# A change to a kernel

A Trainium2 kernel in raw Bass. Each change is traced through the code before it is run; then its result is given, and at the end why.

## The inputs

From the reference program:

~~~python
D_MODEL = 1024
BATCH = 1
SEQ = 256
DEPTH = 2
HEAD_DIM = 64
DIL_PAIRS = ((128, 1), (512, 4), (2048, 16))
N_DIL_GROUPS = len(DIL_PAIRS)
DIL_HEADS_PER_GROUP = 4
DIL_HEADS = N_DIL_GROUPS * DIL_HEADS_PER_GROUP
SB_HEADS = 4
DIL_WIDTH = DIL_HEADS * HEAD_DIM
SB_WIDTH = SB_HEADS * HEAD_DIM
DIL_OUT_WIDTH = DIL_HEADS_PER_GROUP * HEAD_DIM
N_BRANCHES = 2
IN_COLS = 3 * DIL_WIDTH + 3 * SB_WIDTH + N_BRANCHES * D_MODEL
D_FF = 2816
CONV_WIDTH = 3
ROPE_THETA = 500000.0
ROPE_DIM = HEAD_DIM // 4
Q_BLOCK = 128
NORM_EPS = 1e-5
MAX_POS_OFFSET = 4096
MASK_VALUE = -1e30
CHUNK = 64
N_MEM = 256
EPS = 1e-6
NEG_INF = -1e30
H_A = 8
DH_A = 64
D_LAT = 128
H_IDX = 8
DH_IDX = 64
TOPK_MAX = 256
H_B = 4
DH_B = 64
H_C = 16
H_C_KV = 2
G_C = H_C // H_C_KV
DH_C = 64
WINDOW = 128
WIN_CHUNKS = WINDOW // CHUNK
BAND = (WIN_CHUNKS + 1) * CHUNK
H_X = 4
DH_X = 64
D_FF_2 = 4 * D_MODEL
N_BUCKETS = 32
MAX_DIST = 1024
H_BIAS = H_A + H_B + H_C
N_EVEN = (DEPTH + 1) // 2
N_ODD = DEPTH // 2
def setup_inputs(seed=0):
    out = dict(first_inputs(seed))
    for name, value in second_inputs(seed + 1).items():
        if name != "x":
            out[name + "_2"] = value
    return out
def setup_inputs(seed=0):
    import zlib
    import numpy as np
    out = dict(_drawn_inputs(seed))
    spreads = {}
    factors = {'od_sinks_2': 8.0}
    for name, (base, spread) in spreads.items():
        noise = np.random.default_rng([zlib.crc32(name.encode()), seed]).standard_normal(out[name].shape)
        drawn = base * np.exp(spread * noise) if base else spread * noise
        out[name] = __import__('jax').numpy.asarray(drawn.astype(out[name].dtype))
    for name, factor in factors.items():
        out[name] = (out[name] * factor).astype(out[name].dtype)
    return out
~~~

## The kernel

This version passes the check below. Parts that the changes do not touch are left out, as marked.

~~~python
from contextlib import ExitStack
import concourse.bass as bass
import numpy as np
from concourse import mybir
F32 = mybir.dt.float32
F32R = mybir.dt.float32r
BF16 = mybir.dt.bfloat16
I32 = mybir.dt.int32
ALU = mybir.AluOpType
ACT = mybir.ActivationFunctionType
AX = mybir.AxisListType
P = 128
TT = 2
SEQ = TT * P
D = 1024
KD = D // P
DEPTH = 2
HD = 64
DIL = (1, 4, 16)
DIL_WINDOW = (128, 512, 2048)
NG, HG = 3, 4
# ... lines 22 to 32 left out
HA, HB, HC, HX = 8, 4, 16, 4
# ... lines 34 to 55 left out
WIDE_LAG, PAIR_LAG = 2, 2
# ... lines 57 to 69 left out
C_ID, C_ONE, C_TRI, C_SBM, C_ADM, C_HOT, C_INV = 0, 128, 256, 384, 768, 1024, 1536
C_COLS = 1544
M_COLS = 3 * P + 3 * SEQ
# ... lines 73 to 76 left out
def shape_constants():
# ... lines 78 to 96 left out
    for qt in range(TT):
        nk = P * (qt + 1)
# ... lines 99 to 104 left out
class Plan:
    def __init__(self):
        self.chunks = []
        self.jobs = {}
        self.landed = []
        self.slot_total = [0] * RAW
        self.groups = {}
        self.by_number = []
# ... lines 113 to 121 left out
        self.jobs[key] = ids
    def group(self, key, mode):
        self.n_act += mode in ("act", "split")
        self.n_dve += mode in ("dve", "split")
        self.groups[key] = len(self.by_number)
        self.by_number.append((mode, self.n_act, self.n_dve))
def build_network(nc, a, out):
    plan = Plan()
    def rows(w, k0, kc, c0, n):
        return w[k0 * P:(k0 + kc) * P, c0:c0 + n].rearrange("(k p) n -> p k n", p=P)
    def wide(w, c0, n, ks=(0, KD // 2)):
        return [(KD // 2, n, [(0, n, rows(w, k, KD // 2, c0, n))]) for k in ks]
    def tall(w, r0, k):
        return [(2, D, [(0, D, rows(w, r0 // P + j, 2, 0, D))]) for j in range(0, k, 2)]
    plan.group("gains", "act")
    for l in range(DEPTH):
        w = a["w_in"][l]
        for g in range(4):
            plan.group(("x1", l, g), "split")
        if l == 0:
            plan.group("conv", "act")
            plan.group("bias", "act")
        for j in range(QKV1 // 512):
            plan.job(("in1", l, j), wide(w, 512 * j, 512))
        for i in range(NGC):
            plan.job(("gate", l, i), [(KD, GC, [(0, GC, rows(w, 0, KD, QKV1 + GC * i, GC))])])
# ... lines 148 to 154 stand in the diff
            plan.group(("mix", l, g), "split")
        for j in range(2):
            plan.job(("out1", l, j), wide(a["w_out"][l], 512 * j, 512))
        for g in range(4):
            plan.group(("xf", l, g), "split")
        def up(b):
            w = a["w_up"][l]
            plan.job(("up", l, b), [(KD, FB, [(0, FB, rows(w, 0, KD, c0 + b * FB, FB))]) for c0 in (0, FF1)])
# ... lines 163 to 198 left out
        for tt in range(TT):
            plan.group(("ox", l, tt), "split")
        plan.job(("wo", l), tall(a["xa_wo_2"][l], 0, 2))
        for tt in range(TT):
# ... lines 203 to 224 left out
    GAINS_AT = 8 * (FF1 // P)
# ... lines 226 to 231 left out
    with ExitStack() as ctx:
        def sb(name, shape, dt=F32):
            return ctx.enter_context(nc.sbuf_tensor(name, shape, dt))
        def sem(name):
            return ctx.enter_context(nc.semaphore(name))
# ... lines 237 to 243 left out
        mhi = sb("mhi", [P, KD, SEQ], F32R)
        mlo = sb("mlo", [P, KD, SEQ], F32R)
        proj = sb("proj", [P, TT, QKV1])
# ... lines 247 to 249 left out
        o_nat = sb("o_nat", [P, TT, D])
# ... lines 251 to 260 left out
        den = sb("den", [P, TT, 16])
        rden = sb("rden", [P, TT, 16])
        low = sb("low", [P, TT, 16])
        ps = ctx.enter_context(nc.psum_tensor("ps", [P, 8, 512], F32))
        band_dram = nc.dram_tensor("band", [NBIAS, BAND_SKEW * (PITCH + 1) + PITCH], F32, kind="Internal").ap()
        ident = cst[:, C_ID:C_ID + P]
# ... lines 267 to 270 left out
        dil_mask = region[:, 6144:6144 + M_COLS]
# ... lines 272 to 322 left out
        pe_grp = sem("pe_grp")
        grp_act = sem("grp_act")
        grp_dve = sem("grp_dve")
# ... lines 326 to 345 left out
        at_e = sem("at_e")
        at_x = sem("at_x")
        at_joint = sem("at_joint")
        at_ya = sem("at_ya")
# ... lines 350 to 355 stand in the diff
        sb_keep = sem("sb_keep")
        sb_sum = sem("sb_sum")
# ... lines 358 to 364 stand in the diff
        a_low = sem("a_low")
        b_low = sem("b_low")
        m_low = sem("m_low")
        a_sum = sem("a_sum")
# ... lines 369 to 395 left out
        def yb(tt, c):
            return 2 * tt + c % 2
        def in2_banks(l, p):
            late = (((4, (6, 2)), (5, (7, 3))), ((1, (1, 6)), (2, (7, 3))))[l % 2]
            return dict(late).get(p, (yb(0, p), yb(1, p)))
# ... lines 401 to 404 left out
        def unit(qt, slot, w, parts, bias, pv, o_bank, o_col, sel_mask=None):
            return dict(qt=qt, slot=slot, w=w, parts=parts, bias=bias, pv=pv, o_bank=o_bank, o_col=o_col, sel=sel_mask)
        def half(i):
            return 64 * (i % 2)
        def dilated_units():
            us = []
            for qt in range(TT):
                nk = P * (qt + 1)
                for h in range(HG):
                    parts, pv = [], []
                    for g in range(NG):
                        i = g * HG + h
                        b = half(i)
# ... lines 418 to 424 stand in the diff
            return unit(qt, slot, nk, [(0, nk, q(qt), k(nk))], bias(qt, nk), [v(s) for s in range(nk // P)], *o(qt),
                        sel[:, (0, P)[qt]:(0, P)[qt] + nk] if masked else None)
        def out_at(col):
            return lambda qt: ((6, 2)[qt] + col // 512, col % 512)
# ... lines 429 to 432 left out
        def band_of(h):
            return lambda qt, nk: band[:, h, SEQ - nk:SEQ]
        def even_heads():
            hs = []
            for i in range(2 * HB):
                b = half(i)
                hs.append((lambda qt, i=i, b=b: qT[b:b + 64, i // 2, qt * P:qt * P + P],
                           lambda nk, i=i, b=b: qT[b:b + 64, 4 + i // 2, 0:nk], causal, band_of(HA + i // 2),
                           lambda s, i=i: proj[:, s, 2248 + P * (i // 2):2248 + P * (i // 2) + P], i, out_at(P * (i // 2)), False))
            return hs
        def dsa_heads():
            hs = []
            for i in range(HA):
                b = half(i)
                hs.append((lambda qt, i=i, b=b: qT[b:b + 64, 8 + i // 2, qt * P:qt * P + P],
                           lambda nk, i=i, b=b: qT[b:b + 64, 12 + i // 2, 0:nk], causal, band_of(i),
                           lambda s, i=i: proj[:, s, HD * i:HD * i + HD], 2 * HB + i, out_beside(HD * i), True))
            return hs
        def odd_heads():
            hs = []
            for i in range(HC):
                b, kv = half(i), i // 8
                hs.append((lambda qt, i=i, b=b: qT[b:b + 64, i // 2, qt * P:qt * P + P],
                           lambda nk, kv=kv, b=b: qT[b:b + 64, 8 + kv, 0:nk], causal, band_of(i),
                           lambda s, kv=kv: proj[:, s, 1152 + HD * kv:1152 + HD * kv + HD], i, out_at(HD * i), False))
            return hs
        def cross_heads():
            hs = []
            for i in range(HX):
                b = half(i)
                hs.append((lambda qt, i=i, b=b: qT[b:b + 64, i // 2, qt * P:qt * P + P],
                           lambda nk, i=i, b=b: qT[b:b + 64, 2 + i // 2, 0:nk], lambda qt: SEQ, lambda qt, nk: None,
# ... lines 465 to 477 left out
        first_unit, n_units = {}, 0
        units_of = {}
        for k, us in stages:
# ... lines 481 to 488 left out
        for k, us in stages:
# ... lines 490 to 499 left out
        def wait_copied(eng, u):
            by, n = copied_by[u]
            eng.wait_ge(at_yd if by == "dve" else at_ya, n)
# ... lines 503 to 511 left out
        def wait_product(eng, key, tt, c=1):
            if c == 0 and key in by_columns:
                eng.wait_ge(cols_out, TT * by_columns.index(key) + tt + 1)
# ... lines 515 to 521 left out
        def gate_bank(l, c):
            return 9 - plan.groups["y1", l, "b"] % 2 - 4 if c in (1, 3) else 7
# ... lines 524 to 535 left out
        def evs_act2(l, what, j=0):
            base = 12 * DEPTH
            for i in range(l):
                base += 2 * (-(-(EV_COLS if i % 2 == 0 else OD_COLS) // 512) + 2)
# ... lines 540 to 546 stand in the diff
        o_counts = {k: 2 * (i + 1) for i, k in enumerate(order)}
        rs_count, total = {}, 0
# ... lines 549 to 554 stand in the diff
            return work[:, 1536 + 384 * h:1536 + 384 * (h + 1)]
        def sbz(h):
            return work[:, 384 * h:384 * (h + 1)]
        def kdup2(tt, kv):
# ... lines 559 to 579 left out
        def values_of(u, d, pair=False):
            if d["wide"]:
                at = 3072 + 768 * (u % 2)
                return work[:, at:at + d["w"]]
            at = 3072 + 512 * (u // 2 % 3)
            if pair:
                return work[:, at:at + pair_width(d)]
            at += d["w"] * (u % 2)
            return work[:, at:at + d["w"]]
# ... lines 589 to 605 left out
        def _(sp):
# ... lines 607 to 614 left out
            for n in range(1, NCH):
                kc, cols, srcs = plan.chunks[n]
                if n == RAW:
# ... lines 618 to 624 left out
                    sp.dma_start(gain_rows[16:17, :], a["norm_final"].unsqueeze(0)).then_inc(rows_in, 16)
# ... lines 626 to 631 left out
                for c0, w, src in srcs:
                    sp.dma_start(dst[:, :, c0:c0 + w], src).then_inc(landed[n % RAW], 16)
# ... lines 634 to 642 left out
        def _(pool):
# ... lines 644 to 658 left out
            def band_store():
                pool.dma_start(bass.AP(band_dram.tensor, 0, [[line, NBIAS], [PITCH + 1, BAND_SKEW], [1, PITCH]]),
                               band_rows.unsqueeze(1).to_broadcast([NBIAS, BAND_SKEW, PITCH])).then_inc(band_out, 16)
            def band_load(h0, n, i):
# ... lines 663 to 668 stand in the diff
                    pool.dma_start(dil_mask, a["masks"]).then_inc(mask_in, 16)
                    pool.dma_start(gate_bias, a["b_gate"][0].partition_broadcast(P)).then_inc(bgate_in, 16)
                    pool.wait_ge(grp_act, plan.by_number[plan.groups["bias"]][1])
# ... lines 672 to 679 stand in the diff
                    pool.dma_start(o_nat[:], a["mem_2"][0].rearrange("(t p) d -> p t d", p=P)).then_inc(mem_in, 16)
                    pool.wait_ge(mixed, 4 * DEPTH)
                row = rstd_row.unsqueeze(1).to_broadcast([P, 2, SEQ])
                pool.wait_ge(row_ready, row_at("xf", l))
                for b in range(NFB):
# ... lines 685 to 688 left out
                    nc.gpsimd.tensor_tensor(two(up_as), two(up_a), row, ALU.mult).then_inc(a_scaled, 1)
# ... lines 690 to 698 left out
            pool.dma_start(sub_col, a["ev_b_subln_2"][0].unsqueeze(1), allow_slow_non_contiguous=True).then_inc(misc_in, 16)
# ... lines 700 to 707 left out
            for l in range(DEPTH):
# ... lines 709 to 712 left out
                if l % 2 == 0:
                    root(("ckv", l), 2)
                    parts = [[o_nat[:, qt, c0:c0 + 512].rearrange("p (h d) -> p h d", d=P) for c0 in (512, 0)] for qt in range(TT)]
# ... lines 716 to 722 left out
                    for qt, (o, t) in enumerate(parts):
                        nc.gpsimd.tensor_tensor(o, o, r[:, qt].unsqueeze(2).to_broadcast([P, HB, P]), ALU.mult).then_inc(diff_ready, 1)
# ... lines 725 to 747 left out
        def _(pe):
            def half_chunk(n, h, hi, lo, k0, outs, first, final, stream=None, at=(0, 0), middle=None):
                kc, cols, _ = plan.chunks[n]
                kh, m = kc // 2, 2 * n + h
                if stream:
                    place = stream["place"]((k0 + (h + 1) * kh - 1) // 2)
                    stream["need"](place)
                pe.wait_ge(lo_done, m + 1)
                wh = whi[:, m % HL, 0:kh * cols].rearrange("p (k n) -> p k n", k=kh)
                wl = wlo[:, m % HL, 0:kh * cols].rearrange("p (k n) -> p k n", k=kh)
                for tt in range(TT):
                    rows_ = slice(tt * P, tt * P + P)
                    for k in range(kh):
                        kx = k0 + h * kh + k
                        for c0, w, bank in outs[tt]:
                            o = ps[:, bank, at[tt]:at[tt] + w]
                            nc.tensor.matmul(o, hi[:, kx, rows_], wh[:, k, c0:c0 + w], start=first and h == 0 and k == 0 and (tt == 0 or at[1] == 0),
                                             stop=False)
                        for c0, w, bank in outs[tt]:
                            o = ps[:, bank, at[tt]:at[tt] + w]
                            nc.tensor.matmul(o, hi[:, kx, rows_], wl[:, k, c0:c0 + w], start=False, stop=False)
                        for c0, w, bank in outs[tt]:
                            o = ps[:, bank, at[tt]:at[tt] + w]
                            mm = nc.tensor.matmul(o, lo[:, kx, rows_], wh[:, k, c0:c0 + w], start=False,
                                                  stop=final and h == 1 and k == kh - 1 and (tt == 1 or at[1] == 0))
                    mm.then_inc(pe_out, 1)
                    if middle and tt == 0:
                        middle()
                if stream:
                    stream["turn_to"](place + stream["ahead"])
            def turned_half(n, h, bank0, stream=None):
# ... lines 779 to 787 left out
                for k0 in range(0, kh, step):
                    if stream and k0:
                        stream["need"](place(2 * h + 1))
                    for f in range(2):
# ... lines 792 to 796 left out
                        for k in range(k0, k0 + step):
                            kx = kh * h + k
                            mm = nc.tensor.matmul(top, wl[:, k, w], act2[:, kx, 0], start=False, stop=kx == KD - 1)
# ... lines 800 to 818 left out
            def column_chunk(n, hi, lo, k0, bank, first, inside=None):
                for c in range(2):
                    for h in range(2):
# ... lines 822 to 825 left out
                        for tt in range(TT):
# ... lines 827 to 830 left out
                            mm = nc.tensor.matmul(o, xl, wh, start=False, stop=h == 1)
# ... lines 832 to 837 left out
            def tile_chunk(n, hi, lo, k0, bank):
                for tt in range(TT):
                    for c in range(2):
                        o = ps[:, bank(tt, c), :]
                        for h in range(2):
# ... lines 843 to 849 left out
                            mm = nc.tensor.matmul(o, xl, wh, start=False, stop=h == 1)
# ... lines 851 to 869 left out
            def group_bank(key):
                back = 4 if key[0] == "xm" else 2
                t = plan.groups[key]
                if t >= back:
                    mode, na, nd = plan.by_number[t - back]
                    if mode == "act":
                        pe.wait_ge(grp_act, na)
                    else:
                        pe.wait_ge(grp_dve, nd)
                return ps[:, bank_of(key), :]
            def turn_blocks(key, srcs):
                bank = group_bank(key)
                for j, src in enumerate(srcs):
                    mm = nc.tensor.transpose(bank[:, j * P:j * P + P], src, ident)
                mm.then_inc(pe_grp, 1)
# ... lines 885 to 887 left out
            def stream(tag, l, src, ready, gs=(0, 1, 2, 3), spares=(0, 0, 0), ahead=2):
# ... lines 889 to 899 left out
                def need(i):
                    while waited[0] <= i:
# ... lines 902 to 904 left out
                        pe.wait_ge(grp_dve, plan.by_number[plan.groups[tag, l, gs[waited[0]]]][2])
# ... lines 906 to 909 left out
            def attention_steps(key):
                us, u0 = units_of[key], first_unit[key]
                wide_units = us[-1]["w"] > SEQ
                def scores(i):
                    pair = [(u0 + i + j, us[i + j]) for j in range(2)]
                    if pair[0][1]["deep"]:
                        if i >= 4:
                            pe.wait_ge(at_e, u0 + i - 2)
# ... lines 918 to 926 left out
                def turn(i):
                    u, d = u0 + i, us[i]
                    pe.wait_ge(at_e, u + 1)
# ... lines 930 to 932 left out
                    for b in range(d["w"] // P):
                        at = b * P
                        mm = nc.tensor.transpose(turned(u, d)[:, at:at + P], step_of(1536, u, d)[:, at:at + P], ident)
                    mm.then_inc(at_x, 1)
                def turn_joint(i):
# ... lines 938 to 941 left out
                    for b in range(d["w"] // P):
                        at = b * P
                        mm = nc.tensor.transpose(turned(u, d)[:, at:at + P], step_of(1536, u, d)[:, at:at + P], ident)
                    mm.then_inc(at_x, 2)
                def values(i):
                    u, d = u0 + i, us[i]
                    wait_copied(pe, u)
                    vw = d["pv"][0].shape[-1]
                    o = ps[:, d["o_bank"], d["o_col"]:d["o_col"] + vw]
# ... lines 951 to 956 stand in the diff
                    else:
                        turn(i)
                        turn(i + 1)
                def values_pair(i):
# ... lines 961 to 967 stand in the diff
                scores, turn, values = attention_steps(key)
                n = len(us)
                if wide_units:
                    for i in range(n + WIDE_LAG + 1):
                        if i < n and i % 2 == 0:
# ... lines 973 to 980 stand in the diff
                for i in range(0, n + 2 * PAIR_LAG + 2, 2):
                    if i < n:
                        scores(i)
                    if 2 * PAIR_LAG <= i < n + 2 * PAIR_LAG:
                        turn(i - 2 * PAIR_LAG)
                    if 2 * PAIR_LAG + 2 <= i:
                        values(i - 2 * PAIR_LAG - 2)
# ... lines 988 to 990 left out
            def memory_stream(l):
                return stream("mem", l, o_nat, lambda h: pe.wait_ge(mem_in, 16 * (l + 1)))
            def memory_half(l, which, h, bank, sm=None, middle=None):
                half_chunk(plan.jobs["kv", l, which][0], h, ahi, alo, 0, [[(0, 256, bank)], [(0, 256, bank)]], True, True, sm, (0, 256), middle)
# ... lines 995 to 999 left out
            for k in range(KD):
                mm = nc.tensor.transpose(bank[:, 2 * k:2 * k + 2], first_rows[:, k * P:k * P + P], ident[0:2, 0:2])
            mm.then_inc(pe_grp, 1)
            def turn_conv():
# ... lines 1004 to 1009 left out
                for k in range(KD):
                    mm = nc.tensor.transpose(bank[:, GAINS_AT + k * n:GAINS_AT + (k + 1) * n], gain_rows[:, k * P:k * P + P], ident[0:n, 0:n])
                mm.then_inc(pe_grp, 1)
                bank = group_bank("bias")
                nc.tensor.matmul(bank[0:NBIAS, :], work[0:NBUCKET, 3840:3840 + NBIAS], cst[0:NBUCKET, C_HOT:C_HOT + BAND_W],
                                 start=True, stop=True).then_inc(pe_grp, 1)
            sx = stream("x1", 0, x, lambda h: pe.wait_ge((x_in, x_rest_in)[h], 16), spares=(0, 6, 0))
            for l in range(DEPTH):
                def turn_qk(g):
                    c0 = 2 * P * g if g < 6 else 2304 + 2 * P * (g - 6)
# ... lines 1020 to 1042 left out
                pe.wait_ge(grp_act, plan.by_number[plan.groups["qk1", l, 7]][1])
                pe.wait_ge(grp_dve, plan.by_number[plan.groups["qk1", l, 6]][2])
                for h in range(HG):
                    b, blk = half(h), 12 + h // 2
# ... lines 1047 to 1051 left out
                for h in range(HG):
                    pe.wait_ge(sb_keep, HG * l + h + 1)
                    keep = sbk(h)
                    c = ps[:, h, 0:384]
                    nc.tensor.matmul(c[:, 0:P], tri, keep[:, 0:P], start=True, stop=True)
                    nc.tensor.matmul(c[:, P:SEQ], tri, keep[:, P:SEQ], start=True, stop=False)
# ... lines 1058 to 1081 stand in the diff
                    h = i - len(units_of["dil", l]) - PB_AT
# ... lines 1083 to 1094 stand in the diff
                sm["turn_to"](1)
                sf = stream("xf", l, x, x_half(x_count("mix", l)))
                wide_job(("out1", l, 0), mhi, mlo, [yb(0, 0), yb(1, 0)], stream=sm,
                         middles={1: lambda: sm["turn_to"](2)}, before={2: lambda: sm["turn_to"](3)})
                wide_job(("out1", l, 1), mhi, mlo, [yb(0, 1), yb(1, 1)], before={2: lambda: sf["turn_to"](1)})
# ... lines 1100 to 1107 left out
                def down(b):
                    pe.wait_ge(ulo, NFB * l + b + 1)
                    tall_job(("down", l, b), mhi, mlo, 2 * (b % 4), lambda tt, c: yb(tt, c), b == 0, b == NFB - 1,
# ... lines 1111 to 1127 left out
            for l in range(DEPTH):
# ... lines 1129 to 1134 left out
                order = IN2_ORDER[l % 2]
                def blocks_of(c0):
                    return [proj[:, tt, c0 + b * P:c0 + (b + 1) * P] for b in range(2) for tt in range(TT)]
                def taken(*k):
                    pe.wait_ge(grp_act, plan.by_number[plan.groups[(k[0], l) + k[1:]]][1])
                def even_group(k):
# ... lines 1141 to 1159 left out
                    elif k[0] == "idx":
                        qt, g = k[1:]
                        nk = causal(qt)
                        taken("ki")
                        bank = group_bank(key)
                        for i in range(2):
                            h = 4 * (g // 2) + g % 2 + 2 * i
                            b = half(h)
                            mm = nc.tensor.matmul(bank[:, i * SEQ:i * SEQ + nk], qiT[b:b + 64, h // 2, qt * P:qt * P + P],
                                                  kicT[b:b + 64, 0, 0:nk], start=True, stop=True)
                        mm.then_inc(pe_grp, 1)
                    elif k[0] == "ka":
# ... lines 1172 to 1174 left out
                        for b in range(2):
                            mm = nc.tensor.matmul(bank[:, b * SEQ:(b + 1) * SEQ], ukT[:, 2 * k[1] + b, :], kicT[:, 1, :], start=True, stop=True)
# ... lines 1177 to 1294 left out
                def first_up():
# ... lines 1296 to 1306 left out
                    for i, (tt, g) in enumerate(steps):
# ... lines 1308 to 1313 left out
                        for f in range(2):
# ... lines 1315 to 1319 left out
                            for k in (2 * g, 2 * g + 1):
                                mm = nc.tensor.matmul(top, wl[:, k % 4, w], act2[:, k, 0, rows_], start=False, stop=tt == 1 and k == KD - 1)
# ... lines 1322 to 1332 left out
                scores, turn, values = attention_steps(("cross", l))
# ... lines 1334 to 1374 left out
        def _(act):
# ... lines 1376 to 1381 left out
            def split_half(m_last):
                while n_split[0] <= min(m_last, 2 * NCH - 1):
                    m = n_split[0]
                    n, h = divmod(m, 2)
                    kc, cols, _ = plan.chunks[n]
# ... lines 1387 to 1404 left out
            def stream_hi(tag, l, hi, row=None, gs=range(4), col=None):
                for g in gs:
# ... lines 1407 to 1409 left out
                    if col is not None:
                        nc.scalar.activation(hi[:, 2 * g:2 * g + 2, :], two(bank), ACT.Copy, scale=col).then_inc(grp_act, 1)
                    elif row is None:
                        nc.scalar.copy(hi[:, 2 * g:2 * g + 2, :], two(bank)).then_inc(grp_act, 1)
                    else:
                        nc.scalar.activation(hi[:, 2 * g, :], bank[:, 0:SEQ], ACT.Copy, scale=gains[:, 2 * g, row:row + 1])
                        nc.scalar.activation(hi[:, 2 * g + 1, :], bank[:, SEQ:512], ACT.Copy,
                                             scale=gains[:, 2 * g + 1, row:row + 1]).then_inc(grp_act, 1)
            def take(key, dst, scale=1.0, cols=512, func=ACT.Copy):
                group_ready(act, key)
                bank = ps[:, bank_of(key), 0:cols]
                nc.scalar.activation(dst, bank, func, scale=scale).then_inc(grp_act, 1)
            def blocks(t, b0, n=2):
                return t[:, b0:b0 + n, :].rearrange("p b n -> p (b n)")
            def attention(key, each=None):
                us, u0 = units_of[key], first_unit[key]
                n, wide_units = len(us), us[-1]["wide"]
                slots = 2 if wide_units else 4
                def exponents(i):
# ... lines 1429 to 1432 left out
                    s = d["slot"]
                    nc.scalar.activation(step_of(1536, u, d), step_of(0, u, d), ACT.Exp, scale=-1.0,
                                         bias=low[:, d["qt"], s:s + 1], accum_out=den[:, d["qt"], s:s + 1]).then_inc(at_e, 1)
                if wide_units:
                    for i in range(n + WIDE_LAG):
                        if each:
                            each(i)
                        if i < n:
                            exponents(i)
# ... lines 1442 to 1449 stand in the diff
                    if each:
                        each(i)
                        each(i + 1)
                    j = i - 2 * PAIR_LAG
                    if j >= 0 and copied_by[u0 + j][0] == "act":
                        act.wait_ge(at_x, u0 + j + 2)
                        act.wait_ge(at_o, u0 + j - 4)
                        nc.scalar.copy(values_of(u0 + j, us[j], True), turned_pair(u0 + j, us[j])).then_inc(at_ya, 1)
# ... lines 1458 to 1460 left out
            def spread_row(key, l):
                act.wait_ge(row_out, row_at(key, l))
                nc.scalar.copy(rstd_row, ps[:, 0, 0:SEQ]).then_inc(row_ready, 1)
            def memory_hi(l, n0):
                split_half(n0 + 1)
                stream_hi("mem", l, ahi, row=gain_row["mem", l], gs=(0, 1))
                split_half(n0 + 3)
                stream_hi("mem", l, ahi, row=gain_row["mem", l], gs=(2, 3))
            def memory_product(l, which, bank):
                act.wait_ge(rstd_ready, rs_count["mem", l])
                product(("kv", l, which), 1)
                c0 = 256 * ("k", "v").index(which)
# ... lines 1473 to 1477 left out
            nc.scalar.copy(ident_b[:], ident).then_inc(ident_b_ready, 1)
            group_ready(act, "gains")
            nc.scalar.copy(gains[:, :, 0:2], ps[:, bank_of("gains"), 0:2 * KD].rearrange("p (k r) -> p k r", k=KD)).then_inc(grp_act, 1)
            act.wait_ge(grp_act, plan.by_number[plan.groups["gains"]][1])
            def take_conv():
# ... lines 1483 to 1485 left out
                nc.scalar.copy(gains[:, :, 2:GAIN_ROWS], bank[:, GAINS_AT:GAINS_AT + KD * (GAIN_ROWS - 2)].rearrange("p (k r) -> p k r", k=KD)
                               ).then_inc(grp_act, 1)
                group_ready(act, "bias")
                nc.scalar.activation(band_rows, ps[0:NBIAS, 4 + plan.groups["bias"] % 2, :], ACT.Copy, scale=-1.0).then_inc(grp_act, 1)
            for l in range(DEPTH):
# ... lines 1491 to 1511 left out
                for h in range(HG):
                    act.wait_ge(sb_abs, HG * l + h + 1)
                    link(nc.scalar.activation(sba(h), sba(h), ACT.Exp, scale=-1.0))
                for h in range(HG):
                    nc.scalar.activation(sba(h), sba(h), ACT.Ln, bias=1.0).then_inc(sb_ln, 1)
                split_half(f0 + 6)
                for h in range(HG):
                    act.wait_ge(sb_arg, HG * l + h + 1)
                    nc.scalar.activation(sba(h), sba(h), ACT.Exp).then_inc(sb_att, 1)
                split_half(f0 + 10)
# ... lines 1522 to 1532 stand in the diff
                stream_hi("mix", l, mhi, gs=(2, 3))
                n0 = 2 * plan.jobs["out1", l, 1][0]
                split_half(n0 + 3)
                stream_hi("xf", l, ahi, row=gain_row["xf", l], gs=(0, 1))
                split_half(n0 + 7)
                stream_hi("xf", l, ahi, row=gain_row["xf", l], gs=(2, 3))
                def low_a(b):
# ... lines 1540 to 1544 left out
                    nc.scalar.copy(two(low_part), halves_of(6)[1]).then_inc(a_low, 1)
                def low_b(b):
# ... lines 1547 to 1550 left out
                    nc.scalar.copy(two(low_part), halves_of(4)[1]).then_inc(b_low, 1)
                for b in range(NFB):
# ... lines 1553 to 1567 left out
                    nc.scalar.copy(blocks(mhi, 2 * (b % 4)), ut).then_inc(uhi, 1)
# ... lines 1569 to 1584 left out
            for l in range(DEPTH):
                even = l % 2 == 0
                nk = 2 * plan.jobs["kv", l, "v"][0]
# ... lines 1588 to 1597 left out
                order = IN2_ORDER[l % 2]
# ... lines 1599 to 1601 left out
                def even_take(k):
                    key = (k[0], l) + k[1:]
                    if k[0] == "idx":
                        qt, g = k[1:]
                        nk = causal(qt)
# ... lines 1607 to 1773 left out
        def _(dve):
# ... lines 1775 to 1780 left out
            def after(n):
# ... lines 1782 to 1784 left out
            def split_half(m_last):
                while n_split[0] <= min(m_last, 2 * NCH - 1):
                    m = n_split[0]
                    n, h = divmod(m, 2)
                    kc, cols, _ = plan.chunks[n]
# ... lines 1790 to 1798 left out
            def group_bank(key):
                return ps[:, bank_of(key), :]
            def hi_ready(key):
                dve.wait_ge(grp_act, plan.by_number[plan.groups[key]][1])
            def stream_lo(tag, l, hi, lo, row=None, gs=range(4), col=None):
                for g in gs:
# ... lines 1805 to 1813 left out
                    else:
# ... lines 1815 to 1818 left out
                        ins.then_inc(grp_dve, 1)
            def blocks(t, b0, n=2):
                return t[:, b0:b0 + n, :].rearrange("p b n -> p (b n)")
            def lo_of(key, hi, lo, b0):
                hi_ready(key)
                nc.vector.tensor_tensor(blocks(lo, b0), group_bank(key), blocks(hi, b0).bitcast(F32), ALU.subtract).then_inc(grp_dve, 1)
# ... lines 1825 to 1835 left out
            def attention(key, before=None, each=None):
                us, u0 = units_of[key], first_unit[key]
                n, wide_units = len(us), us[-1]["wide"]
                slots = 2 if wide_units else 4
                def joined(i):
                    u, d = u0 + i, us[i]
                    qt, s = d["qt"], d["slot"]
                    dve.wait_ge(at_e, u + 2)
                    share = rden[:, qt, s + 1:s + 2]
                    link(nc.vector.reciprocal(share, den[:, qt, s + 1:s + 2]))
                    link(nc.vector.scalar_tensor_tensor(out=share, in0=den[:, qt, s:s + 1], scalar=small[:, 7, 2:3], in1=share, op0=ALU.mult, op1=ALU.mult))
                    e0, e1 = step_of(1536, u, d), step_of(1536, u + 1, us[i + 1])
                    nc.vector.scalar_tensor_tensor(out=e0, in0=e1, scalar=share, in1=e0, op0=ALU.mult, op1=ALU.add).then_inc(at_joint, 1)
                def biased(i):
                    u, d = u0 + i, us[i]
                    dve.wait_ge(at_s, u + 1)
                    if u >= slots:
                        dve.wait_ge(at_e, u - slots + 1)
                    s = d["slot"]
# ... lines 1855 to 1857 left out
                if wide_units:
                    for i in range(n + WIDE_LAG):
                        if before:
                            before(i)
                        if i < n:
                            biased(i)
# ... lines 1864 to 1871 stand in the diff
                    return
                for i in range(0, n + 2 * PAIR_LAG, 2):
                    if before:
                        before(i)
# ... lines 1876 to 1882 left out
                    if j >= 0 and copied_by[u0 + j][0] == "dve":
                        dve.wait_ge(at_x, u0 + j + 2)
                        dve.wait_ge(at_o, u0 + j - 4)
                        nc.vector.tensor_copy(values_of(u0 + j, us[j], True), turned_pair(u0 + j, us[j])).then_inc(at_yd, 1)
# ... lines 1887 to 1889 left out
            def norm_out(key, first, n, dst, ended, sums=True, outputs=True):
                us, u0 = units_of[key], first_unit[key]
                d = us[first]
                qt, s, bank, col = d["qt"], d["slot"], d["o_bank"], d["o_col"]
                r = rden[:, qt, s:s + n]
                dve.wait_ge(at_o, u0 + ended)
                if sums and key[0] == "odd":
                    link(nc.vector.tensor_tensor(r, den[:, qt, s:s + n], small[:, 12 + qt, s:s + n], ALU.add))
                    link(nc.vector.reciprocal(r, r))
                elif sums:
                    link(nc.vector.reciprocal(r, den[:, qt, s:s + n]))
                if outputs:
                    nc.vector.tensor_tensor(dst, ps[:, bank, col:col + n * HD].rearrange("p (h d) -> p h d", d=HD),
                                            r.unsqueeze(2).to_broadcast([P, n, HD]), ALU.mult).then_inc(o_ready, 1)
            def heads_of(t, tt, c0, n, d=HD):
                return t[:, tt, c0:c0 + n * d].rearrange("p (h d) -> p h d", d=d)
# ... lines 1906 to 1937 left out
            for l in range(DEPTH):
# ... lines 1939 to 1951 left out
                def take_qk(g):
                    key = ("qk1", l, g)
                    group_ready(dve, key)
                    if g in (0, 2, 6):
                        nc.vector.tensor_scalar(blocks(qT, 2 * g), group_bank(key), -SCALE, None, ALU.mult).then_inc(grp_dve, 1)
                    else:
                        nc.vector.tensor_copy(blocks(qT, 2 * g), group_bank(key)).then_inc(grp_dve, 1)
# ... lines 1959 to 1985 left out
                for h in range(HG):
                    dve.wait_ge(sb_z, HG * l + h + 1)
                    n = mark(nc.vector.tensor_tensor(sbz(h), ps[:, h, 0:384], cst[:, C_SBM:C_SBM + 384], ALU.add))
                    after(n)
                    nc.vector.scalar_tensor_tensor(out=sba(h), in0=sbz(h), scalar=-1.0, in1=sbz(h), op0=ALU.mult, op1=ALU.max).then_inc(sb_abs, 1)
                split_half(f0 + 5)
                gate_out(1)
                for h in range(HG):
                    dve.wait_ge(sb_ln, HG * l + h + 1)
                    nc.vector.scalar_tensor_tensor(out=sbk(h), in0=sbz(h), scalar=0.0, in1=sba(h), op0=ALU.min,
                                                   op1=ALU.subtract).then_inc(sb_keep, 1)
                split_half(f0 + 6)
                for h in range(HG):
                    dve.wait_ge(sb_sum, HG * l + h + 1)
# ... lines 2000 to 2008 stand in the diff
                split_half(f0 + 11)
                if l == 0:
                    dve.wait_ge(mask_in, 16)
# ... lines 2012 to 2023 stand in the diff
                    return mark(nc.vector.tensor_tensor(gt, ps[:, yb(tt, c), :], gt, ALU.mult))
                def gate_a(c, n):
                    for tt in range(TT):
                        product(("pa", l), tt, c)
                        o = o_nat[:, tt, 512 * c:512 * c + 512]
                        n = mark(nc.vector.tensor_tensor(o, ps[:, 4 + 2 * c + tt, :], gates[:, tt, 512 * c:512 * c + 512], ALU.mult))
                    after(n)
                    for tt in range(TT):
                        o = o_nat[:, tt, 512 * c:512 * c + 512]
# ... lines 2033 to 2039 stand in the diff
                dve.wait_ge(gate_done, 2 * l + 2)
                gate_a(0, n)
                split_half(f0 + 2 * NGC + 5)
                stream_lo("mix", l, mhi, mlo, gs=(0, 1))
# ... lines 2044 to 2046 left out
                stream_lo("mix", l, mhi, mlo, gs=(2, 3))
                def add_out(j):
                    for tt in range(TT):
                        product(("out1", l, j), tt)
                        xs = x[:, tt, 512 * j:512 * j + 512]
                        ins = nc.vector.tensor_tensor(xs, xs, ps[:, yb(tt, j), :], ALU.add)
# ... lines 2053 to 2424 left out
                    nc.vector.tensor_reduce(low[:, d["qt"], d["slot"]:d["slot"] + 2], scores_pair(u), AX.X, ALU.min).then_inc(at_t, 2)
# ... lines 2426 to 2554 left out
~~~

## The check

Each version is built for the chip and then run in the instruction-level simulator with its race detector on. The run must end, and the outputs must be finite and agree with the reference within bounds. A version can fail by a data race, a semaphore race, a deadlock, NaN or inf, wrong values, a read of memory that it has not written, or a refusal by the build. The simulator fills memory that was never written with NaN and refuses most reads of bytes that still belong to an earlier tile.

## Change 1, to the kernel above

~~~diff
--- before.py
+++ after.py
@@ -148,7 +148,7 @@
         for g in range(8):
             plan.group(("qk1", l, g), "act" if g % 2 else "dve")
         for g in ("b", "a"):
-            plan.group(("y1", l, g), "split")
+            plan.group(("y1", l, g), "split" if g == "b" else "act")
         plan.job(("pb", l), tall(a["w_proj_b"][l], 0, 2))
         plan.job(("pa", l), tall(a["w_proj_a"][l], 0, 2))
         for g in range(4):
@@ -350,6 +350,10 @@
         at_yd = sem("at_yd")
         at_o = sem("at_o")
         o_ready = sem("o_ready")
+        share_ready = sem("share_ready")
+        spread_ready = sem("spread_ready")
+        attended_hi = sem("attended_hi")
+        attended_lo = sem("attended_lo")
         sb_z = sem("sb_z")
         sb_abs = sem("sb_abs")
         sb_ln = sem("sb_ln")
@@ -358,7 +362,6 @@
         sb_arg = sem("sb_arg")
         sb_att = sem("sb_att")
         cols_out = sem("cols_out")
-        sb_o = sem("sb_o")
         mixed = sem("mixed")
         row_out = sem("row_out")
         row_ready = sem("row_ready")
@@ -418,7 +421,7 @@
                         parts.append((g * nk, nk, qT[b:b + 64, i // 2, qt * P:qt * P + P], qT[b:b + 64, 6 + i // 2, 0:nk]))
                         pv += [proj[:, s, 1536 + i * HD:1536 + i * HD + HD] for s in range(qt + 1)]
                     at = (0, 3 * P)[qt]
-                    us.append(unit(qt, h, 3 * nk, parts, dil_mask[:, at:at + 3 * nk], pv, 6, (qt * HG + h) * HD))
+                    us.append(unit(qt, h, 3 * nk, parts, dil_mask[:, at:at + 3 * nk], pv, 6, SEQ * (h // 2) + P * qt))
             return us
         def head_unit(qt, q, k, nk_of, bias, v, slot, o, masked):
             nk = nk_of(qt)
@@ -540,7 +543,7 @@
             nj = -(-(EV_COLS if l % 2 == 0 else OD_COLS) // 512)
             place = IN2_ORDER[l % 2].index(j) if what == "in2" else 0
             return base + 2 * (1 + {"v": 0, "in2": 1 + place, "k": 1 + nj}[what])
-        order = [(k, l) for l in range(DEPTH) for k in ("sb", "dil")]
+        order = [("dil", l) for l in range(DEPTH)]
         for l in range(DEPTH):
             order += [("dsa", l)] if l % 2 == 0 else [("odd a", l), ("odd b", l)]
             order.append(("cross", l))
@@ -549,6 +552,7 @@
         for k in norms:
             total += 1
             rs_count[k] = total
+        attended, spread, shares = o_nat[:, 0, 0:512], o_nat[:, 1, 0:512], o_nat[:, 0, 512:1024]
         def sbk(h):
             return work[:, 3072 + 384 * h:3072 + 384 * (h + 1)]
         def sba(h):
@@ -663,6 +667,10 @@
                 at = BAND_SKEW * i
                 src = bass.AP(band_dram.tensor, h0 * line + P - 1 - at, [[PITCH, BAND_SKEW], [line, n], [1, SEQ]])
                 pool.dma_start(band[at:at + BAND_SKEW, 0:n, :], src).then_inc(band_in, 16)
+            def spread_shares(l):
+                pool.wait_ge(share_ready, l + 1)
+                nc.gpsimd.tensor_copy(spread.rearrange("p (t h d) -> p t h d", t=TT, h=HG), rden[:, :, 0:HG].unsqueeze(3).to_broadcast([P, TT, HG, HD])
+                                      ).then_inc(spread_ready, 1)
             for l in range(DEPTH):
                 root(("x1", l), 2)
                 if l == 0:
@@ -672,8 +680,11 @@
                     band_store()
                     pool.wait_ge(band_out, 16)
                     pool.dma_start(gain_b[:], a["norm_final"].partition_broadcast(P)).then_inc(gainb_in, 16)
+                    spread_shares(l)
                     pool.wait_ge(gate_pre, 2 * NGC)
                     pool.dma_start(gate_bias, a["b_gate"][1].partition_broadcast(P)).then_inc(bgate_in, 16)
+                else:
+                    spread_shares(l)
                 root(("xf", l), 2)
                 if l == DEPTH - 1:
                     pool.wait_ge(pe_grp, plan.groups["mix", l, 3] + 1)
@@ -951,6 +962,17 @@
                     for b, v in enumerate(d["pv"]):
                         mm = nc.tensor.matmul(o, values_of(u, d)[:, b * P:b * P + P], v, start=b == 0, stop=b == len(d["pv"]) - 1)
                     mm.then_inc(at_o, 2 if d["joint"] else 1)
+                def column_values(i):
+                    pair = [(u0 + i + j, us[i + j]) for j in range(2)]
+                    for u, _ in pair:
+                        wait_copied(pe, u)
+                    n = len(us[i]["pv"])
+                    for b in range(n):
+                        for u, d in pair:
+                            row = half(d["slot"])
+                            mm = nc.tensor.matmul(ps[row:row + HD, d["o_bank"], d["o_col"]:d["o_col"] + P], d["pv"][b],
+                                                  values_of(u, d)[:, b * P:(b + 1) * P], start=b == 0, stop=b == n - 1)
+                    mm.then_inc(at_o, 2)
                 def turn_pair(i):
                     if us[i]["joint"]:
                         turn_joint(i)
@@ -961,7 +983,7 @@
                     values(i)
                     if not us[i]["joint"]:
                         values(i + 1)
-                return scores, turn_pair if not wide_units else turn, values_pair if not wide_units else values
+                return scores, turn_pair if not wide_units else turn, values_pair if not wide_units else column_values
             def attention(key, each=None):
                 us = units_of[key]
                 wide_units = us[-1]["w"] > SEQ
@@ -973,8 +995,9 @@
                             scores(i)
                         if WIDE_LAG <= i < n + WIDE_LAG:
                             turn(i - WIDE_LAG)
-                        if WIDE_LAG + 1 <= i:
-                            values(i - WIDE_LAG - 1)
+                        j = i - WIDE_LAG - 2
+                        if j >= 0 and j % 2 == 0:
+                            values(j)
                         if each:
                             each(i)
                     return
@@ -1058,24 +1081,28 @@
                     nc.tensor.matmul(c[:, P:SEQ], ones, keep[:, SEQ:384], start=False, stop=True)
                     nc.tensor.matmul(c[:, SEQ:384], tri, keep[:, SEQ:384], start=True, stop=True).then_inc(sb_sum, 1)
                 gate_half(5)
-                for h in range(HG):
-                    pe.wait_ge(sb_att, HG * l + h + 1)
-                    att = sba(h)
-                    v = [proj[:, s, 2816 + h * HD:2816 + (h + 1) * HD] for s in range(TT)]
-                    nc.tensor.matmul(ps[:, 6, h * HD:(h + 1) * HD], att[:, 0:P], v[0], start=True, stop=True)
-                    at = (HG + h) * HD
-                    nc.tensor.matmul(ps[:, 6, at:at + HD], att[:, P:SEQ], v[0], start=True, stop=False)
-                    nc.tensor.matmul(ps[:, 6, at:at + HD], att[:, SEQ:384], v[1], start=False, stop=True).then_inc(sb_o, 1)
-                def turn_branch(g):
-                    c0 = 512 * ("a", "b").index(g)
-                    turn_blocks(("y1", l, g), [o_nat[:, tt, c0 + b * P:c0 + (b + 1) * P] for b in range(2) for tt in range(TT)])
+                bank = group_bank(("y1", l, "b"))
+                for h in range(0, HG, 2):
+                    pe.wait_ge(sb_att, HG * l + h + 2)
+                    def head_out(i, q0, q1):
+                        return bank[i * HD:(i + 1) * HD, SEQ * (h // 2) + q0:SEQ * (h // 2) + q1]
+                    def value(i, s):
+                        return proj[:, s, 2816 + (h + i) * HD:2816 + (h + i + 1) * HD]
+                    for i in range(2):
+                        nc.tensor.matmul(head_out(i, 0, SEQ), value(i, 0), sba(h + i)[:, 0:SEQ], start=True, stop=False)
+                    for i in range(2):
+                        mm = nc.tensor.matmul(head_out(i, P, SEQ), value(i, 1), sba(h + i)[:, SEQ:384], start=False, stop=True)
+                mm.then_inc(pe_grp, 1)
                 for f in (6, 7):
                     gate_half(f)
-                pe.wait_ge(o_ready, o_counts["sb", l])
-                turn_branch("b")
-                def attended():
-                    pe.wait_ge(o_ready, o_counts["dil", l])
-                    turn_branch("a")
+                def turn_shares():
+                    bank = group_bank(("y1", l, "a"))
+                    pe.wait_ge(spread_ready, l + 1)
+                    wait_copied(pe, first_unit["dil", l] + len(units_of["dil", l]) - 1)
+                    for b in range(2):
+                        for qt in range(TT):
+                            mm = nc.tensor.transpose(bank[:, SEQ * b + P * qt:SEQ * b + P * qt + P], spread[:, SEQ * qt + P * b:SEQ * qt + P * b + P], ident)
+                    mm.then_inc(pe_grp, 1)
                 def between_heads(i):
                     if 8 + i < 2 * NGC:
                         gate_half(8 + i)
@@ -1083,12 +1110,13 @@
                     if 0 <= h < 2:
                         if h == 0:
                             pe.wait_ge(at_t, first_unit["dil", l] + len(units_of["dil", l]))
-                        half_chunk(plan.jobs["pb", l][0], h, mhi, mlo, 2, [[(0, 512, yb(tt, 0)), (512, 512, yb(tt, 1))] for tt in range(TT)], True, True,
-                                   middle=attended if h else None)
+                        half_chunk(plan.jobs["pb", l][0], h, mhi, mlo, 2, [[(0, 512, yb(tt, 0)), (512, 512, yb(tt, 1))] for tt in range(TT)], True, True)
+                        if h == 0:
+                            turn_shares()
                     if i == 1:
                         pe.wait_ge(grp_dve, plan.by_number[plan.groups["y1", l, "b"]][2])
                 attention(("dil", l), between_heads)
-                pe.wait_ge(grp_dve, plan.by_number[plan.groups["y1", l, "a"]][2])
+                pe.wait_ge(attended_lo, l + 1)
                 pe.wait_ge(gate_pre, 2 * NGC * (l + 1))
                 tall_job(("pa", l), mhi, mlo, 0, lambda tt, c: 4 + 2 * c + tt, True, True)
                 sm = stream("mix", l, o_nat, lambda h: pe.wait_ge(mixed, 4 * l + 2 * h + 2), ahead=1)
@@ -1442,8 +1470,8 @@
                         j = i - WIDE_LAG
                         if j >= 0 and copied_by[u0 + j][0] == "act":
                             act.wait_ge(at_x, u0 + j + 1)
-                            if u0 + j >= 2:
-                                act.wait_ge(at_o, u0 + j - 1)
+                            if u0 + j - j % 2:
+                                act.wait_ge(at_o, u0 + j - j % 2)
                             nc.scalar.copy(values_of(u0 + j, us[j]), turned(u0 + j, us[j])).then_inc(at_ya, 1)
                     return
                 for i in range(0, n + 2 * PAIR_LAG, 2):
@@ -1522,11 +1550,13 @@
                 take(("y1", l, "b"), blocks(mhi, 2))
                 split_half(f0 + 11)
                 attention(("dil", l), each=lambda i: split_half(f0 + 10 + i))
+                take(("y1", l, "a"), shares)
                 act.wait_ge(gate_pre, 2 * NGC * (l + 1))
                 for c0 in (D, 0):
                     nc.scalar.activation(gates[:, :, c0:c0 + D], gates[:, :, c0:c0 + D], ACT.Sigmoid).then_inc(gate_done, 1)
                 split_half(f0 + 2 * NGC + 4)
-                take(("y1", l, "a"), blocks(mhi, 0))
+                act.wait_ge(o_ready, o_counts["dil", l])
+                nc.scalar.copy(blocks(mhi, 0), attended).then_inc(attended_hi, 1)
                 split_half(f0 + 2 * NGC + 5)
                 stream_hi("mix", l, mhi, gs=(0, 1))
                 split_half(f0 + 2 * NGC + 7)
@@ -1864,8 +1894,8 @@
                         j = i - WIDE_LAG
                         if j >= 0 and copied_by[u0 + j][0] == "dve":
                             dve.wait_ge(at_x, u0 + j + 1)
-                            if u0 + j >= 2:
-                                dve.wait_ge(at_o, u0 + j - 1)
+                            if u0 + j - j % 2:
+                                dve.wait_ge(at_o, u0 + j - j % 2)
                             nc.vector.tensor_copy(values_of(u0 + j, us[j]), turned(u0 + j, us[j])).then_inc(at_yd, 1)
                         if each:
                             each(i)
@@ -2000,9 +2030,6 @@
                     nc.vector.tensor_tensor(sba(h), ps[:, h, 0:384], sbz(h), ALU.subtract).then_inc(sb_arg, 1)
                 split_half(f0 + 7)
                 gate_out(2)
-                dve.wait_ge(sb_o, HG * (l + 1))
-                for tt in range(TT):
-                    nc.vector.tensor_copy(o_nat[:, tt, 512:768], ps[:, 6, SEQ * tt:SEQ * (tt + 1)]).then_inc(o_ready, 1)
                 split_half(f0 + 10)
                 lo_of(("y1", l, "b"), mhi, mlo, 2)
                 gate_out(3)
@@ -2012,12 +2039,16 @@
                 def between(i, after=False):
                     if after != (i >= len(units_of["dil", l])):
                         return
+                    if after and i == len(units_of["dil", l]) + 1:
+                        dve.wait_ge(at_e, first_unit["dil", l] + len(units_of["dil", l]))
+                        nc.vector.reciprocal(rden[:, :, 0:HG], den[:, :, 0:HG]).then_inc(share_ready, 1)
                     if i % 2 == 0 and i:
                         gate_out(3 + i // 2)
                     split_half(f0 + 10 + i)
                 attention(("dil", l), between, lambda i: between(i, True))
-                for qt in range(TT):
-                    norm_out(("dil", l), HG * qt, HG, heads_of(o_nat, qt, 0, HG), TT * HG)
+                dve.wait_ge(at_o, first_unit["dil", l] + len(units_of["dil", l]))
+                dve.wait_ge(grp_act, plan.by_number[plan.groups["y1", l, "a"]][1])
+                nc.vector.tensor_tensor(attended, ps[:, 6, :], shares, ALU.mult).then_inc(o_ready, 2)
                 def gate_b(c, tt):
                     product(("pb", l), tt)
                     gt = gates[:, tt, D + 512 * c:D + 512 * c + 512]
@@ -2033,7 +2064,8 @@
                         nc.vector.tensor_tensor(o, o, gates[:, tt, D + 512 * c:D + 512 * c + 512], ALU.add).then_inc(mixed, 1)
                 dve.wait_ge(gate_done, 2 * l + 1)
                 gate_b(0, 0)
-                lo_of(("y1", l, "a"), mhi, mlo, 0)
+                dve.wait_ge(attended_hi, l + 1)
+                nc.vector.tensor_tensor(blocks(mlo, 0), attended, blocks(mhi, 0).bitcast(F32), ALU.subtract).then_inc(attended_lo, 1)
                 n = gate_b(0, 1)
                 split_half(f0 + 2 * NGC + 4)
                 gate_b(1, 0)
~~~

### Trace

1. The diff in order.
- Group `("y1", l, "a")` changes from split to act.
- Semaphores `share_ready`, `spread_ready`, `attended_hi` and `attended_lo` appear, and `sb_o` goes.
- The dilated units' `o_col` becomes `SEQ * (h // 2) + P * qt` in bank 6.
- `o_counts` loses its "sb" entries.
- `attended`, `spread` and `shares` become views of `o_nat`.
- Pool gains `spread_shares`.
- PE gains `column_values` (pairs, at_o +2) with a later schedule.
- The sb value products go transposed straight into the y1 b bank, and `turn_shares` replaces the branch transposes.
- ACT takes y1 a into `shares` and copies `attended` to mhi.
- The copy waits on at_o are rounded to pairs.
- DVE drops the sb copy, adds an early reciprocal, one multiply and a new lo subtraction.

2. Sb product layout. The old code used `att[:, 0:P]` (query tile 0, keys 0), `att[:, P:SEQ]` (tile 1, keys 0) and `att[:, SEQ:384]` (tile 1, keys 1). The new code gives v0.T @ att[:, 0:256] into columns 0..255 and adds v1.T @ att[:, 256:384] into 128..255. Rows are i*64, columns SEQ*(h//2). The old transposes put feature block b, tile tt at column 256b+128tt, and block b holds heads 2b and 2b+1. The layouts match.

3. Do the interleaved groups clear each other? i=0 writes partitions 0-63 and i=1 writes 64-127. The Trainium skill (PSUM) has a first matmul clear bits only over the bank × the quadrants written. The i=1 start spares i=0's open sum. At h=2 the start clears the bits of finished columns but leaves their data. Closed.

4. Is the y1 b bank free this early? `group_bank` waits for group t-2, qk1 6, which was already awaited on grp_dve. Gate chunks 1 and 3 use `9 - parity - 4`, the other of banks 4 and 5. Chunk 2 uses bank 7, and the sb sums use banks 0-3. Free.

5. Removed waits. `dve.wait_ge(sb_o, ...)` also implied that PE had read `sba`, at work 1536..3071. ACT's dilated exponents overwrite that range, but ACT first runs `take(("y1", l, "b"), ...)`, whose pe_grp increment sits on the last sb matmul. DVE's score scratch starts at 0, over `sbz`, which only DVE reads. DVE also passes `lo_of(("y1", l, "b"))`. The old o_nat copy has no remaining reader.

6. Dilated values. Unit order is qt, then h, so pairs are heads (0,1) and (2,3) of one qt. The lhsT is v [128,64], the rhs a [128,128] block, and the output rows are 0 or 64. qt=0 has 3 blocks (384 columns), qt=1 has 6 (768). The `pv` order g then s equals the `g * nk + s*P` column order. Starts lie in disjoint quadrants within a pair. at_o rises 2 per pair, 8 in all.

7. Schedule, WIDE_LAG 2, n 8, i = 0..10. values(0) runs at i=4, (2) at 6, (4) at 8, (6) at 10, so none is lost. Copy 2 waits at_o u0+2, met by values(0) at i=4, which needs copies 0 and 1. Copy 3 has the same wait. Copies 4 and 5 need values(2) at i=6, whose inputs are copies 2 and 3. Copy 7 waits u0+6, from values(4) at i=8, while turn(7) is at i=9. Even if a turn needs the immediately preceding copy, turn(4) at i=6 needs copy 3, whose only output need is values(0). Buffer `u % 2` is overwritten only after the pair using it. No cycle.

8. Where does `turn_shares` run? PB_AT is not printed. The passing version's second pb half waited on all dilated outputs, whose last product, values(7), came at i=10. So h=1 has to be i=10 and PB_AT is 1. `turn_shares` is then at i=9, after turn(7), and `wait_copied` for unit 7 can be met. Had it been at i=8 it would hang; the old order excludes that.

9. Share chain. At i=9 DVE's `each` follows copy 7. It waits at_e u0+8 and takes the reciprocal of den, with share_ready. Pool, having finished band_out, copies and raises spread_ready. DVE's `gate_out(7)` at i=8 needs gate halves 14 and 15, done by PE at i=6 and 7. `split_half(f0 + 18)` precedes the reciprocal. ACT's f0+19 comes before its copy 7; the old version already needed that to finish before values(7), and pb half 0 still precedes `turn_shares`. No cycle.

10. Which bank does y1 a take? It is 4 or 5, probably shared with turned scores; the placement line is omitted. A 768-column unit spans at least two banks, and unit 7 is the last turned. Waiting for its copy releases its area; unit 6's release depends on the omitted wait in `turn`. Gate chunk 3 in that bank is read by `gate_out(3)` before the dilated loop on DVE.

11. Share layout. `spread` column is 256t+64h+d. Transposing `[SEQ*qt + P*b, +P)` into `SEQ*b + P*qt` gives row r the inverse sum of head 2b + r//64, query tile qt. Bank 6 has the same arrangement, so the elementwise multiply normalizes correctly. One PSUM input and one SBUF input is legal on VectorE. Pool touches only SBUF, with three free dims.

12. o_nat hazards. `spread` (tile 1, 0:512) is overwritten in gate_a after the pa product, after the transposes on PE. `shares` is read by DVE and later overwritten by DVE, after its attended_hi wait, which follows that read through o_ready and ACT's copy. `attended` is read by ACT, and attended_hi is awaited before gate_a(0). In layer 1 Pool's write follows share_ready 2, which descends from PE work issued after layer 0's mix transposes. rden's second write follows spread_ready 1 through PE, ACT and DVE.

13. Counts. o_ready is +2 per dilated stage, matching `2 * (i + 1)` without sb. y1 a increments only grp_act, once, between y1 b and mix. `group_bank` for mix 1 sees mode act and waits grp_act, ACT being that bank's group reader. pa writes banks 4-7 after attended_lo, which follows the bank 6 multiply and ACT's take. mhi blocks 0-1 are complete by then.

14. Deadlock at the tail? ACT: take y1 a, sigmoids, split f0+20, wait o_ready. DVE: at_o and grp_act, multiply, gate_b(0,0) on gate_done, then attended_hi. Each wait between the two is met by something earlier on the other queue.

15. Weighing. No fault follows from the printed lines. The remaining risks are fp32 outputs at partition 64 under the builder, where the Trainium skill allows column starts at 0/32/64/96, and the omitted bank and `turn` lines. The riskiest new access is the y1 a transposes into a bank used by turned scores, closed by `wait_copied(pe, first_unit[...] + len(...) - 1)`. The forecast is a pass.

Verdict before the run: it passes the check (chance of passing: 80 in 100).

### Result

The version passed the check. It also gave the right result on a Trainium2 chip.

## Why change 1 passed

A near version failed with a data race:

~~~text
PsumBankConflict: PSUM bank conflict (core 0): PE WRITE(ps) and the earlier Activation READ(ps) both use PSUM bank 4, partitions 0-31, and nothing orders them: the earlier instruction is Activation instruction #100 and engine PE is only synchronized with Activation instructions through #98.
Prior Instruction I-9837 : ACT TensorCopy wait:S[at_o]>=6 out=[dt.float32@work_set+3840:[[4608, 128], [1, 768]]] in=[dt.float32@ps_set+2048:[[4096, 128], [1, 768]]]  update:S[at_ya]++1
[cut]
~~~

From that version to this one:

~~~diff
--- before.py
+++ after.py
@@ -1099,4 +1099,5 @@
                     bank = group_bank(("y1", l, "a"))
                     pe.wait_ge(spread_ready, l + 1)
+                    wait_copied(pe, first_unit["dil", l] + len(units_of["dil", l]) - 1)
                     for b in range(2):
                         for qt in range(TT):
~~~

The weak place is `turn_shares`. Without its `wait_copied` line it would transpose `spread` into the bank of `("y1", l, "a")` while the last dilated unit's turned scores may still be read. The message's ACT copy reads 768 columns from `ps_set+2048`, the start of bank 4, so it spans banks 4 and 5. Its output at `work_set+3840` is 3072 + 768, and its wait is `at_o` ≥ 6. That fits unit 7 of the first dilated stage.

Nothing else orders that copy. `group_bank` looks back only to `("qk1", l, 7)`. `spread_ready` descends from `at_e` and a DVE reciprocal, so from the exponents and not from the copy. The near version differs only by lacking `wait_copied(pe, first_unit["dil", l] + len(units_of["dil", l]) - 1)`. Its run reports a PE write to bank 4 against ACT #100, with PE synchronized only through #98. The PE write has no id, but it is likely the first transpose of `turn_shares`.

With the line, PE waits for `at_ya`, which that copy increments. The ordering comes from the code. The Trainium skill's PSUM page states the bank × quadrant rule behind the message, and says such a collision returns an error and can corrupt data.

The trace in hindsight. The forecast was right. Step 10 decided it: it took the y1 a bank as shared with turned scores and named the wait on unit 7's copy; step 15 repeated this as the riskiest access.

Step 9 is false in "At i=9 DVE's `each` follows copy 7". The message shows that copy on ACT, incrementing `at_ya`, so the reciprocal at i=9 follows `at_e` and never the copy. That gap makes the explicit wait necessary.

Step 7's count is confirmed: copy 7 waits for 0 + 7 - 1 = 6. Step 8's `PB_AT` of 1 was inferred; the loop ends at i=10, which supports it.

Steps 8 and 10 rested on left-out lines. The message settles the shared bank 4, and the pass settles unit 6's release and the builder's acceptance of outputs at partition 64.

To carry over. When a PE write is moved ahead of a stage's last output, check that it waits for the final evacuation copy of any PSUM bank it reuses. A semaphore chain that starts at the exponents does not cover a later copy on the same engine.
